# A change to a kernel

A Trainium2 kernel in Tile. Each change is traced through the code before it is run; then its result is given, and at the end why.

## The inputs

From the reference program:

~~~python
D_MODEL = 1024
BATCH = 1
SEQ = 1024
DEPTH = 1
DEC_BATCH = 8
DEC_SEQ = 8
PAST_LEN = 8192
PAGE_SIZE = 128
MIX_WIDTH = D_MODEL
W_A = MIX_WIDTH // 4
W_B = MIX_WIDTH // 4
W_C = MIX_WIDTH // 4
W_D = MIX_WIDTH - W_A - W_B - W_C
CONV_W = 4
RG_HEADS = 4
RG_HD = W_A // RG_HEADS
RG_C = 8.0
SSD_HEAD_DIM = 64
SSD_HEADS = W_B // SSD_HEAD_DIM
SSD_GROUPS = 2
SSD_STATE = 64
SSD_CHUNK = 64
SSD_BC = SSD_GROUPS * SSD_STATE
SSD_CONV_CH = W_B + 2 * SSD_BC
GDN_HEAD_DIM = 64
GDN_HEADS = W_C // GDN_HEAD_DIM
GDN_CHUNK = 64
GDN_CONV_CH = 3 * W_C
S5_GROUP = 16
S5_GROUPS = W_D // S5_GROUP
S5_STATE = 64
ALPHA = (2.0 * DEPTH) ** 0.25
BETA_OUT = (8.0 * DEPTH) ** -0.25
IN_SPLITS = (W_A, W_A,
             SSD_CONV_CH, SSD_HEADS, W_B,
             GDN_CONV_CH, GDN_HEADS, GDN_HEADS, W_C,
             W_D, W_D)
IN_COLS = sum(IN_SPLITS)
kernel_name = "hybrid_rglru_ssd_gdn_s5_step"
F32 = jnp.float32
_first_inputs = setup_inputs
_narrow_inputs = setup_inputs
~~~

The reference program's inputs, by name, type and shape:

~~~text
x_prompt: float32 [1, 1024, 1024]
x_sample: float32 [8, 8, 1024]
cache_rglru_conv: float32 [1, 8, 3, 256]
state_rglru: float32 [1, 8, 256]
cache_ssd_conv: float32 [1, 8, 3, 512]
state_ssd: float32 [1, 8, 4, 64, 64]
cache_gdn_conv: float32 [1, 8, 3, 768]
state_gdn: float32 [1, 8, 4, 64, 64]
state_s5_re: float32 [1, 8, 16, 64]
state_s5_im: float32 [1, 8, 16, 64]
w_in: float32 [1, 1024, 2828]
w_out: float32 [1, 1024, 1024]
ln_g: float32 [1, 1024]
ln_b: float32 [1, 1024]
rg_conv_w: float32 [1, 4, 256]
rg_conv_b: float32 [1, 256]
rg_gate_a_w: float32 [1, 4, 64, 64]
rg_gate_a_b: float32 [1, 256]
rg_gate_x_w: float32 [1, 4, 64, 64]
rg_gate_x_b: float32 [1, 256]
rg_lambda: float32 [1, 256]
ssd_conv_w: float32 [1, 4, 512]
ssd_conv_b: float32 [1, 512]
ssd_dt_bias: float32 [1, 4]
ssd_a_log: float32 [1, 4]
ssd_d: float32 [1, 4]
ssd_norm_w: float32 [1, 256]
gdn_conv_w: float32 [1, 4, 768]
gdn_conv_b: float32 [1, 768]
gdn_dt_bias: float32 [1, 4]
gdn_a_log: float32 [1, 4]
gdn_norm_w: float32 [1, 64]
s5_lambda_re: float32 [1, 16, 64]
s5_lambda_im: float32 [1, 16, 64]
s5_log_dt: float32 [1, 16]
s5_b_re: float32 [1, 16, 64, 16]
s5_b_im: float32 [1, 16, 64, 16]
s5_c_re: float32 [1, 16, 16, 64]
s5_c_im: float32 [1, 16, 16, 64]
s5_d: float32 [1, 256]
s5_glu_w: float32 [1, 256, 256]
s5_glu_b: float32 [1, 256]
~~~

## The kernel

This version passes the check below. Parts that the changes do not touch are left out, as marked.

~~~python
import math
from contextlib import ExitStack
import concourse.bass as bass
import concourse.tile as tile
from concourse import mybir
from concourse._compat import with_exitstack
F32 = mybir.dt.float32
F32R = mybir.dt.float32r
F16 = mybir.dt.float16
BF = mybir.dt.bfloat16
I32 = mybir.dt.int32
AF = mybir.ActivationFunctionType
OP = mybir.AluOpType
AX = mybir.AxisListType.X
PS = bass.MemoryType.PSUM
DR = bass.MemoryType.DRAM
P = 128
NP = 1024
NS = 64
T = NP + NS
CL = NP + 88
SW = CL + 3
NB = 8
ALPHA = 2.0 ** 0.25
BLOCKS = ((0, 320), (320, 704), (704, 1088))
C_AX, C_AG, C_XBC, C_DT, C_BG, C_QKV, C_BD, C_CG, C_DU, C_DG = (
    0, 256, 512, 1024, 1028, 1284, 2052, 2060, 2316, 2572)
def seqs(ap):
    return ap.rearrange("p (b e) -> p b e", e=11)
def toks(ap):
    return ap.rearrange("p (b e) -> p b e", e=8)
@with_exitstack
def hybrid_step(ctx, tc, I, O, dbg=None):
# ... lines 34 to 37 left out
    V = nc.vector
    G = nc.gpsimd
    tt, ts, stt = V.tensor_tensor, V.tensor_scalar, V.scalar_tensor_tensor
    I = {k: v[0] if k not in ("x_prompt", "x_sample") else v for k, v in I.items()}
    con = ctx.enter_context(tc.tile_pool(name="con", bufs=1))
    xp = ctx.enter_context(tc.tile_pool(name="xp", bufs=1))
    wp = ctx.enter_context(tc.tile_pool(name="wp", bufs=4))
    sm = ctx.enter_context(tc.tile_pool(name="sm", bufs=8))
    bp = ctx.enter_context(tc.tile_pool(name="bp", bufs=2))
    cs = ctx.enter_context(tc.tile_pool(name="cs", bufs=6))
    cc = ctx.enter_context(tc.tile_pool(name="cc", bufs=2))
    dp_ = tc.tile_pool(name="dp", bufs=11, reuse_waits="tile")
    dp = dp_.__enter__()
    pg = ctx.enter_context(tc.tile_pool(name="pg", bufs=2, space=PS))
    pm = ctx.enter_context(tc.tile_pool(name="pm", bufs=3, space=PS))
    dr = ctx.enter_context(tc.tile_pool(name="dr", bufs=1, space=DR))
    uid = [0]
    def nm(s):
        uid[0] += 1
        return f"{s}_{uid[0]}"
    def const(shape, dt=F32, name="c"):
        n = nm(name)
        return con.tile(shape, dt, name=n, tag=n)
    def early(shape, dt=F32, name="c"):
        n = nm(name)
        return dp.tile(shape, dt, name=n, tag=n, bufs=1)
    def strip(pool, dt=F32, name="s"):
        return pool.tile([P, SW], dt, name=nm(name), tag="s")
    def tmp(name="t", dt=F32):
        return bp.tile([P, 256], dt, name=nm(name), tag="t")
    def small(shape, dt=F32, name="m"):
        n = 4 * math.prod(shape[1:])
        return sm.tile(shape, dt, name=nm(name), tag="m%d" % n, bufs={144: 5, 72: 1, 64: 4, 48: 2}.get(n, 8))
    banks = {"b": 2, "i": 3, "s": 1}
    turn = [0]
    def bank(name="p", tag="b"):
        if tag == "e":
            tag = "bisibi"[turn[0] % 6]
            turn[0] += 1
        return pm.tile([P, 512], F32, name=nm(name), tag=tag, bufs=banks[tag])
    def run(g):
        for _ in g:
            pass
    def merge(*streams):
        live = [[g, 0.0, w] for g, w in streams]
        while live:
            e = min(live, key=lambda e: e[1] / e[2])
            try:
                c = next(e[0])
                e[1] += c
                yield c
            except StopIteration:
                live.remove(e)
    def dump(name, ap):
        if dbg is not None and name in dbg:
            nc.sync.dma_start(dbg[name], ap)
    def bc(ap, n):
        return ap.unsqueeze(2).to_broadcast([ap.shape[0], ap.shape[1], n])
    def row(a):
        return a.rearrange("(o d) -> o d", o=1)
    xs2 = I["x_sample"].rearrange("b j d -> (b j) d")
    xp2 = I["x_prompt"][0]
    def load_x(i, x):
        n = NS if i == 0 else P
        nc.sync.dma_start(x[:n, :1024], xs2 if i == 0 else xp2[P * (i - 1):P * i])
        return x, n
    w_in = I["w_in"].rearrange("(k p) e -> p k e", p=P)
    lo_eng = [V]
    def load_w(parts, kn=4, pool=None):
        n = sum(b - a for a, b in parts)
        his, los = [], []
        if pool is not None:
            kp = 8 if 8 * n <= SW else 4
            big = [[strip(pool, F32R, name=nm_)[:, :kp * n].rearrange("p (k n) -> p k n", k=kp) for _ in range(8 // kp)] for nm_ in ("wh", "wl")]
        for k0 in range(0, 8, kn):
            wr = wp.tile([P, 536], F32, name=nm("wr"), tag="wr", bufs=2)
# ... lines 114 to 118 left out
            if pool is None:
                hv_, lv = (wp.tile([P, 536], F32R, name=nm(t), tag=t)[:, :kn * n].rearrange("p (k n) -> p k n", k=kn) for t in ("wh", "wl"))
# ... lines 121 to 139 left out
    def add_rows(key, src, n, w):
        rows[key] = at[0]
        G.dma_start(prm[at[0]:at[0] + n, :w], src)
        at[0] += n
# ... lines 144 to 162 left out
    xh = xp.tile([P, 8, T], F32R, name="xh", tag="xh")
    xl = xp.tile([P, 8, T], F32R, name="xl", tag="xl")
    def x_tile(i):
        x, n = load_x(i, strip(cs, name="x"))
        c0 = 0 if i == 0 else NS + P * (i - 1)
        for q in range(2):
            px = bank("px", "e")
            pv = px.rearrange("p (k t) -> p k t", k=4)
            for k in range(4):
                kk = 4 * q + k
                tr(pv[:, k, :n], x[:n, kk * P:(kk + 1) * P], idf[:n, :n])
            act(xh[:, 4 * q:4 * q + 4, c0:c0 + n], pv[:, :, :n], AF.Copy)
            tt(xl[:, 4 * q:4 * q + 4, c0:c0 + n], pv[:, :, :n], xh[:, 4 * q:4 * q + 4, c0:c0 + n].bitcast(F32), OP.subtract)
    pcol = const([P, off[6]], F32, "pcol")
    def columns():
        pps = bank("pps", "e")
        for t in range(6):
            tr(pps[:, off[t]:off[t + 1]], prm[:nrow[t], t * P:(t + 1) * P], idf[:nrow[t], :nrow[t]])
        V.tensor_copy(pcol, pps[:, :off[6]])
        for t0, r0, r1_ in ((0, 0, 5), (2, 0, 5), (4, 0, 5), (0, n768, n768 + 5), (2, n768, n768 + 5), (0, n512, nhalf)):
            z = pcol[:, off[t0]:off[t0 + 2]].rearrange("p (t r) -> p t r", t=2)[:, :, r0:r1_]
            ts(z, z, 0.5, None, op0=OP.mult)
        act(nega, hv[:, 8:16], AF.Exp)
        ts(nega, nega, -1.0, None, op0=OP.mult)
    nega = const([P, 8], F32, "nega")
    tiles_of = {"gdn_conv_w": 6, "ssd_conv_w": 4, "rg_conv_w": 2}
    def col(key, i):
        j, t = divmod(i, tiles_of.get(key, 6))
        c = off[t] + rows[key] + j
        return pcol[:, c:c + 1]
    def cached(key, i):
        c = off[i] + rows[key]
        return pcol[:, c:c + 24].rearrange("p (b e) -> p b e", e=3)
    def gemm_block(w, a, b, evac):
        whi, wlo = w
        ps = pg.tile([P, 512], F32, name=nm("pg"), tag="g")
        o = ps[:, :b - a]
        for k in range(8):
            mm(o, whi[k], xh[:, k, a:b], start=(k == 0), stop=False)
            mm(o, whi[k], xl[:, k, a:b], start=False, stop=False)
            mm(o, wlo[k], xh[:, k, a:b], start=False, stop=(k == 7))
        evac(a, b, o)
    def gemm_ch(c0, evac):
        w = load_w([(c0, c0 + P)])
        for a, b in BLOCKS:
            gemm_block(w, a, b, evac)
            yield 3.7
    flip = [0]
    def copy_out(dst, src):
        flip[0] += 1
        if flip[0] % 4:
            act(dst, src, AF.Copy)
        else:
            V.tensor_copy(dst, src)
    def gemm_strip(c0, key, i, pool):
        s = strip(pool, name="z")
        G.memset(s[:, 0:3], 0.0)
        G.tensor_copy(seqs(s[:, 1027:SW])[:, :, 0:3], cached(key, i))
        def evac(a, b, o):
            if a == 0:
                copy_out(seqs(s[:, 1027:SW])[:, :, 3:11], toks(o[:, :NS]))
                copy_out(s[:, 3:3 + b - NS], o[:, NS:])
            else:
                copy_out(s[:, 3 + a - NS:3 + b - NS], o)
        yield from gemm_ch(c0 + P * i, evac)
        return s
    def conv(s, wkey, bkey, i, nt):
        acc = strip(cc, name="acc")
        act(acc[:, :CL], s[:, :CL], AF.Identity, bias=col(bkey, i), scale=col(wkey, i))
        for j in range(1, 4):
            stt(acc[:, :CL], s[:, j:j + CL], col(wkey, j * nt + i), acc[:, :CL], OP.mult, OP.add)
        return acc
    def keep_tail(s, dst):
        G.tensor_copy(dst[:, 0:3], s[:, 1024:1027])
        G.tensor_copy(dst[:, 3:27].rearrange("p (b e) -> p b e", e=3), seqs(s[:, 1027:SW])[:, :, 8:11])
    def silu_compact(s, acc):
        a0, s0 = seqs(acc[:, NP:CL])[:, :, 3:11], toks(s[:, 0:NS])
        act(s0, a0, AF.Tanh)
        act(s[:, NS:T], acc[:, :NP], AF.Tanh)
        stt(s0, s0, 1.0, a0, OP.add, OP.mult)
        stt(s[:, NS:T], s[:, NS:T], 1.0, acc[:, :NP], OP.add, OP.mult)
    def new_tails():
        return tmp("tails")[:, :162].rearrange("p (t e) -> p t e", e=27)
    def store_tails(gt, nt, oi):
        t = 0
        while t < nt:
            n = min(2, nt - t)
            pt = bank("pt")
            for j in range(n):
                tr(pt[:27, j * P:(j + 1) * P], gt[:, t + j], idf)
            o = tmp("tl")
            copy_out(o[:27, :n * P], pt[:27, :n * P])
            nc.sync.dma_start(O[oi][0, 0, :, t * P:(t + n) * P], o[0:3, :n * P])
            nc.sync.dma_start(O[oi + 8][0].rearrange("b r c -> (b r) c")[:, t * P:(t + n) * P], o[3:27, :n * P])
            t += n
# ... lines 258 to 295 left out
    def rsqrt_fine(o, x, n):
        b = small([P, n], name="b")
        V.tensor_copy(b, x.bitcast(I32))
        ts(b, b, -0.5, 1597463007.0, op0=OP.mult, op1=OP.add)
        y = small([P, n], I32, name="y")
        V.tensor_copy(y, b)
        y = y.bitcast(F32)
        for i in range(4):
            tt(b, y, y, OP.mult)
            tt(b, b, x, OP.mult)
            ts(b, b, -0.5, 1.5, op0=OP.mult, op1=OP.add)
            tt(o if i == 3 else y, y, b, OP.mult)
    ud_d = [dr.tile([P, 8, 136], F32, name=f"dud{i}", tag=f"dud{i}") for i in range(2)]
    def load_s5():
        for i, key in enumerate(("ssd_dt_bias", "gdn_dt_bias", "ssd_a_log", "gdn_a_log", "ssd_d")):
            nc.sync.dma_start(hv[:, 4 * i:4 * i + 4], row(I[key]).to_broadcast([P, 4]))
        for j, key in enumerate(("s5_lambda_re", "s5_lambda_im")):
            nc.sync.dma_start(s5in[:8, j * P:(j + 1) * P], I[key].rearrange("(q g) n -> q (g n)", g=2))
        nc.sync.dma_start(s5in[:8, 256:258], I["s5_log_dt"].rearrange("(q g) -> q g", g=2))
        for j, key in enumerate(("s5_c_re", "s5_c_im")):
            for g in range(2):
                nc.sync.dma_start(s5in[:, 258 + j * P + g * 64:258 + j * P + g * 64 + 64], I[key].rearrange("(q g) i n -> g q i n", g=2)[g])
        nc.sync.dma_start(s5in[:, 514:770], row(I["s5_d"]).to_broadcast([P, 256]))
        for j, key in enumerate(("state_s5_re", "state_s5_im")):
            nc.sync.dma_start(s5in[:64, 770 + j * P:770 + (j + 1) * P], I[key].rearrange("b (q g) n -> (b q) (g n)", g=2))
    def u_tiles():
# ... lines 322 to 334 left out
        for i in range(2):
            nc.sync.dma_start(ud_d[i], us[i])
            U = strip(dp, name="U")[:, :T].rearrange("p (g c) -> p g c", g=8)
# ... lines 338 to 341 left out
    bg_d = dr.tile([9, P, 256], F32, name="bgd", tag="bgd")
    def gemm_tok():
        whi, wlo = load_w([(C_DT, C_DT + 260), (C_BD, C_BD + 8)], 2, cs)
        for i in range(9):
            c0 = 0 if i == 0 else NS + P * (i - 1)
            ps = pg.tile([P, 512], F32, name=nm("pg"), tag="g")
            o = ps[:, :268]
            for k in range(8):
                mm(o, xh[:, k, c0:c0 + P], whi[k], start=(k == 0), stop=False)
                mm(o, xl[:, k, c0:c0 + P], whi[k], start=False, stop=False)
                mm(o, xh[:, k, c0:c0 + P], wlo[k], start=False, stop=(k == 7))
            z = strip(cs, name="bg")
            t, g = z[:, :268], z[:, 268:524]
            act(t, o, AF.Copy)
# ... lines 356 to 360 left out
    def decays(x, bias, na):
        xb = small([P, 9, 4], name="xb")
        tt(xb, x, bias.rearrange("p (o h) -> p o h", o=1).to_broadcast([P, 9, 4]), OP.add)
        d = softplus(xb.rearrange("p a b -> p (a b)"), 36)
        dt = const([P, 9, 4], F32, "dt")
        V.tensor_copy(dt.rearrange("p a b -> p (a b)"), d)
        da = small([P, 9, 4], name="da")
        tt(da, dt, na.rearrange("p (o h) -> p o h", o=1).to_broadcast([P, 9, 4]), OP.mult)
        daf = da.rearrange("p a b -> p (a b)")
        ps = bank("ac")
        mm(ps[:, 4:36], tri, daf[:, 4:36], start=True, stop=True)
        mm(ps[:, 0:4], tris, daf[:, 0:4], start=True, stop=True)
        mm(ps[:, 44:76], ones, daf[:, 4:36], start=True, stop=True)
        mm(ps[:, 40:44], seqm, daf[:, 0:4], start=True, stop=True)
        ac = const([P, 9, 4], F32, "ac")
        acf = ac.rearrange("p a b -> p (a b)")
        V.tensor_copy(acf, ps[:, 0:36])
        nac = const([P, 9, 4], F32, "nac")
        nacf = nac.rearrange("p a b -> p (a b)")
        ts(nacf, acf, -1.0, None, op0=OP.mult)
        ea = const([P, 9, 4], F32, "ea")
        act(ea, ac, AF.Exp)
        el = const([P, 9, 4], F32, "el")
        act(el.rearrange("p a b -> p (a b)"), ps[:, 40:76], AF.Exp)
        ed = const([P, 9, 4], F32, "ed")
        tt(ed.rearrange("p a b -> p (a b)"), ps[:, 40:76], nacf, OP.add)
        act(ed, ed, AF.Exp)
        return dt, ac, nac, ea, el, ed
    def chunk_cols(ti):
        return (0, NS) if ti == 0 else (NS + P * (ti - 1), P)
    magic = 1.5 * 2.0 ** 23
    yd_d = [dr.tile([P, 8, 136], F32, name=f"ydd{i}", tag=f"ydd{i}") for i in range(2)]
    zd_d = [dr.tile([P, T], F32, name=f"zdd{i}", tag=f"zdd{i}") for i in range(2)]
    def s5(dp):
        def dk(name):
            return dp.tile([P, 512], F32, name=nm(name), tag="k", bufs=4)
        def dt_(name):
            return dp.tile([P, 512], F32, name=nm(name), tag="w", bufs=4)
        def cmul(o, a, b, sh, e0=V, e1=V, conj=False):
            n = math.prod(sh)
            d = {1: "p (a) -> p a", 2: "p (a b) -> p a b", 3: "p (a b c) -> p a b c"}[len(sh)]
            kw = dict(zip("abc", sh))
            for j, (u, v, op) in enumerate((((a[0], b[0]), (a[1], b[1]), OP.add if conj else OP.subtract),
                                            ((a[0], b[1]), (a[1], b[0]), OP.subtract if conj else OP.add))):
                x, y = (dt_("cm")[:, :n].rearrange(d, **kw) for _ in range(2))
                e0.tensor_tensor(x, *u, OP.mult)
                e1.tensor_tensor(y, *v, OP.mult)
                e0.tensor_tensor(o[j], x, y, op)
# ... lines 409 to 462 left out
        def pr2(t, a, b):
            return t[:, 0, a:b], t[:, 1, a:b]
# ... lines 465 to 492 left out
        u4 = small([P, 2, 8], name="u4")
        cmul((u4[:, 0], u4[:, 1]), (u2[:, 0], u2[:, 1]), (u2[:, 0], u2[:, 1]), [8])
        u8 = early([P, 2, 8], F32, "u8")
        cmul((u8[:, 0], u8[:, 1]), (u4[:, 0], u4[:, 1]), (u4[:, 0], u4[:, 1]), [8])
        sq = small([P, 2, 8], name="sq")
        tt(sq, u8, u8, OP.mult)
        nr = small([P, 8], name="nr")
        tt(nr, sq[:, 0], sq[:, 1], OP.add)
        ts(nr, nr, -0.5, 1.5, op0=OP.mult, op1=OP.add)
        for j in range(2):
            tt(u8[:, j], u8[:, j], nr, OP.mult)
        ck = dk("ck")
        ctr = ck[:, 0:384].rearrange("p (r m) -> p r m", r=3)
        pc = bank("s5c", "e")
        for j in range(2):
            tr(pc[:, j * P:(j + 1) * P], s5in[:, 258 + j * P:258 + (j + 1) * P], idf)
        V.tensor_copy(ctr[:, 0:2], pc[:, :256].rearrange("p (a b) -> p a b", a=2))
        ts(ctr[:, 2], pc[:, P:256], -1.0, None, op0=OP.mult)
        drow = s5in[:, 514:770]
        kk = dk("kk")
        kst, dm = kk[:, :256], kk[:, 256:]
        G.affine_select(dm.rearrange("p (g i) -> p g i", i=16), drow.rearrange("p (g i) -> p g i", i=16), pattern=[[0, 16], [1, 16]],
                        compare_op=OP.is_equal, fill=0.0, base=112, channel_multiplier=-1)
        kv = kst.rearrange("p (q g i) -> p q g i", q=8, g=2)
        dv = dm.rearrange("p (q g i) -> p q g i", q=8, g=2)
        hin = early([P, 2, 64], F32, "hin")
        ph = bank("hin", "e")
        for j, key in enumerate(("state_s5_re", "state_s5_im")):
            tr(ph[:, j * 64:(j + 1) * 64], s5in[:64, 770 + j * P:770 + (j + 1) * P], idf[:64, :64])
        V.tensor_copy(hin, ph[:, :P].rearrange("p (a b) -> p a b", a=2))
        sf = early([P, 2, 72], F32, "sf")
        cd = dk("cd").rearrange("p (r q g i) -> p r q g i", r=2, q=8, g=2)
        G.memset(cd, 0.0)
        for r_ in range(2):
            for g in range(2):
                sl = slice(g * 64, (g + 1) * 64)
                G.tensor_copy(cd[sl, r_, :, g], ctr[sl, 2 * r_].rearrange("p (q i) -> p q i", i=16))
        def sums(hf):
            q0 = 4 * hf
            ab = strip(dp, name="ab")[:, :1024].rearrange("p (r q s j) -> p r q s j", r=2, q=4, s=8)
            pe = [pwr[:, r_, q0:q0 + 4].unsqueeze(3).to_broadcast([P, 4, 8, 16]) for r_ in range(2)]
            be = [bb[:, r_, q0:q0 + 4].unsqueeze(2).to_broadcast([P, 4, 8, 16]) for r_ in range(2)]
            cmul((ab[:, 0], ab[:, 1]), pe, be, [4, 8, 16])
            abf = ab.rearrange("p r q s j -> p r q (s j)")
            lg = strip(dp, name="lg")[:, :1024].rearrange("p (r q m) -> p r q m", r=2, q=4)
            for r_ in range(2):
                pl = bank("lg", "e")
                for q in range(4):
                    tr(pl[:, q * P:(q + 1) * P], abf[:, r_, q], idf)
                act(lg[:, r_].rearrange("p q m -> p (q m)"), pl, AF.Copy)
            pkk = bank("kst", "e")[:, :P].rearrange("p (q m) -> p q m", q=4)
            for q in range(4):
                for r_ in range(2):
                    mm(pkk[:, q], abf[:, r_, q], cd[:, r_, q0 + q].rearrange("p g i -> p (g i)"), start=(r_ == 0), stop=(r_ == 1))
            tt(kv[:, q0:q0 + 4].rearrange("p q g i -> p q (g i)"), pkk, dv[:, q0:q0 + 4].rearrange("p q g i -> p q (g i)"), OP.add)
            return lg
        def lags(hf):
            tz = strip(dp, name="tz")[:, :1024].rearrange("p (g t i) -> p g t i", g=8, t=8)
            for tp in range(2):
                pt = bank("tz", "e")
                for j in range(4):
                    t = 4 * tp + j
                    mm(pt[:, j * P:(j + 1) * P], wid[:, 16 * (7 - t):16 * (7 - t) + P], kst[:, hf * P:(hf + 1) * P], start=True, stop=True)
                act(tz[:, :, 4 * tp:4 * tp + 4], pt.rearrange("p (t g i) -> p g t i", t=4, g=8), AF.Copy)
            return tz
        def outs(hf):
            q0 = 4 * hf
            lo = strip(dp, name="lo")[:, :1024].rearrange("p (r q t i) -> p r q t i", r=2, q=4, t=8)
            pa = [pwa[:, r_, q0:q0 + 4].unsqueeze(3).to_broadcast([P, 4, 8, 16]) for r_ in range(2)]
            ce = [ctr[:, r_].rearrange("p (q i) -> p q i", i=16)[:, q0:q0 + 4].unsqueeze(2).to_broadcast([P, 4, 8, 16]) for r_ in range(3)]
            n = [4, 8, 16]
            for j, (u, v) in enumerate((((pa[0], ce[0]), (pa[1], ce[1])), ((pa[0], ce[2]), (pa[1], ce[0])))):
                x, y = (dt_("cm").rearrange("p (a b c) -> p a b c", a=4, b=8) for _ in range(2))
                G.tensor_tensor(x, *u, OP.mult)
                G.tensor_tensor(y, *v, OP.mult)
                G.tensor_tensor(lo[:, j], x, y, OP.subtract)
            return lo.rearrange("p r q t i -> p r q (t i)")
        def table(hf):
            q0 = 4 * hf
            tab = strip(dp, name="tab")[:, :1024].rearrange("p (r q c) -> p r q c", r=2, q=4)
            for j in range(2):
                (V if hf == 0 else G).tensor_copy(tab[:, j, :, 0], u8[:, j, q0:q0 + 4])
            s = 1
            while s < P:
                cmul(tuple(tab[:, j, :, s:2 * s] for j in range(2)), tuple(tab[:, j, :, 0:s] for j in range(2)),
                     tuple(tab[:, j, :, s - 1:s].to_broadcast([P, 4, s]) for j in range(2)), [4, s], *((V, V) if hf == 0 else (G, G)))
                s *= 2
            return tab[:, 0], tab[:, 1]
        def half_run(hf, U, lg, lo, tz, tab):
            q0 = 4 * hf
            g_ = strip(dp, name="G")[:, :T].rearrange("p (r q c) -> p r q c", r=2, q=4)
            for q in range(4):
                pv = bank("G", "e")[:, :272].rearrange("p (r c) -> p r c", r=2)
                for r_ in range(2):
                    for g in range(2):
                        mm(pv[g * 64:(g + 1) * 64, r_], lg[:, r_, q, g * 64:(g + 1) * 64], U[:, 2 * q + g], start=True, stop=True)
                act(g_[:, :, q], pv, AF.Copy)
            gp = g_[:, :, :, 8:]
            gd = strip(dp, name="gd")[:, :1024].rearrange("p (r q c) -> p r q c", r=2, q=4)
            cmul((gd[:, 0], gd[:, 1]), tab, (gp[:, 0], gp[:, 1]), [4, P], V, V, conj=True)
            for q in range(4):
                for r_ in range(2):
                    V.tensor_tensor_scan(gd[:, r_, q], mag8[:, q0 + q:q0 + q + 1].to_broadcast([P, P]), gd[:, r_, q], 0.0, OP.mult, OP.add)
            H = strip(dp, name="H")[:, :1096].rearrange("p (r q c) -> p r q c", r=2, q=4)
            V.memset(H[:, :, :, 8:9], 0.0)
            for r_ in range(2):
                V.tensor_copy(H[:, r_, :, 0:8], hin[:, r_].rearrange("p (b q) -> p q b", q=8)[:, q0:q0 + 4])
            cmul((H[:, 0, :, 9:], H[:, 1, :, 9:]), tab, (gd[:, 0], gd[:, 1]), [4, P], V, V)
            for r_ in range(2):
                V.tensor_copy(sf[:, r_, 64 + q0:64 + q0 + 4], H[:, r_, :, 136])
            a8 = tuple(bc(pw[:, r_, 8, q0:q0 + 4], 8) for r_ in range(2))
            hs = dt_("hs")[:, :64].rearrange("p (r q b) -> p r q b", r=2, q=4)
            cmul((hs[:, 0], hs[:, 1]), a8, (H[:, 0, :, 0:8], H[:, 1, :, 0:8]), [4, 8])
            for r_ in range(2):
                tt(sf[:, r_, 0:64].rearrange("p (b q) -> p q b", q=8)[:, q0:q0 + 4], hs[:, r_], g_[:, r_, :, 0:8], OP.add)
            ys = strip(dp, name="ys")[:, :T].rearrange("p (g c) -> p g c", g=8)
            tzf = tz.rearrange("p g t i -> p g (t i)")
            ysv = ys.rearrange("p (q g) c -> p g q c", g=2)
            for q in range(0, 4, 2):
                pv = [bank("y", "e")[:, :272].rearrange("p (q c) -> p q c", q=2) for _ in range(2)]
                for j in range(2):
                    for g2 in range(2):
                        mm(pv[g2][:, j], tzf[:, 2 * (q + j) + g2], U[:, 2 * (q + j) + g2], start=True, stop=False)
                    for r_ in range(2):
                        for g2 in range(2):
                            sl = slice(g2 * 64, (g2 + 1) * 64)
                            mm(pv[g2][:, j], lo[sl, r_, q + j], H[sl, r_, q + j, 0:136], start=False, stop=(r_ == 1))
                for g2 in range(2):
                    act(ysv[:, g2, q:q + 2], pv[g2], AF.Gelu)
            nc.sync.dma_start(yd_d[hf], ys)
            yt = strip(dp, name="yt")[:, :T].rearrange("p (t c) -> p t c", t=8)
            for g in range(8):
                nc.sync.dma_start(yt[g * 16:(g + 1) * 16], yd_d[hf][:, g].rearrange("(t i) c -> i t c", i=16))
            return yt.rearrange("p t c -> p (t c)")
        yield
        U0, U1 = U_
        lg0 = sums(0)
        lg1 = sums(1)
        tab0 = table(0)
        tz0 = lags(0)
        lo0 = outs(0)
        y0 = half_run(0, U0, lg0, lo0, tz0, tab0)
        tab1 = table(1)
        tz1 = lags(1)
        lo1 = outs(1)
        y1 = half_run(1, U1, lg1, lo1, tz1, tab1)
        pt = bank("sf", "e")
        for r_ in range(2):
            tr(pt[:72, r_ * P:(r_ + 1) * P], sf[:, r_], idf)
        o = tmp("sfo")
        V.tensor_copy(o[:72], pt[:72, :256])
        for r_ in range(2):
            nc.sync.dma_start(O[16 + r_][0].rearrange("b (q g) n -> (b q) (g n)", g=2), o[:64, r_ * P:(r_ + 1) * P])
            nc.sync.dma_start(O[8 + r_][0, 0].rearrange("(q g) n -> q (g n)", g=2), o[64:72, r_ * P:(r_ + 1) * P])
        yield
        glu = strip(dp, name="glu")[:, :512].rearrange("p (k f) -> p k f", k=2)
        nc.sync.dma_start(glu, I["s5_glu_w"].rearrange("(k p) f -> p k f", p=P))
        yts = (y0, y1)
        for f in range(2):
            s = strip(dp, name="sg")
            for a, b in BLOCKS:
                pb = bank("glu", "e")
                for k in range(2):
                    mm(pb[:, :b - a], glu[:, k, f * P:(f + 1) * P], yts[k][:, a:b], start=(k == 0), stop=(k == 1))
                act(s[:, a:b], pb[:, :b - a], AF.Tanh, bias=col("s5_glu_b", f), scale=0.5)
            stt(s[:, :T], s[:, :T], 1.0, yts[f], OP.add, OP.mult)
            nc.sync.dma_start(zd_d[f], s[:, :T])
    def gammas(wk, ti, ac, nac, heads, ptag, stag, bufs):
        n = NS if ti == 0 else P
        pr_ = bank("gam", ptag)
        pv = pr_[:n, :4 * n].rearrange("p (h t) -> p h t", h=4)
        neg = negs if ti == 0 else negp
        mm(pv, idb[:n, :n], neg.unsqueeze(1).to_broadcast([n, 4, n]), start=True, stop=False)
        for j, h in enumerate(heads):
            mm(pv[:, j], ac[:n, ti, h:h + 1].to_broadcast([n, n]), idf[:n, :n], start=False, stop=(j == 3), is_transpose=True)
        g = wk.tile([P, 4, P], F32, name=nm("gam"), tag=stag, bufs=bufs)
        for j, h in enumerate(heads):
            act(g[:n, j, :n], pv[:, j], AF.Exp, bias=nac[:n, ti, h:h + 1])
        return g
    def h4(z):
        return z.rearrange("p (h d) -> p h d", h=4)
    HO = (0, 2, 1, 3)
    def norms(tiles):
        ps = bank("ssq")
        pv = ps[:, :36].rearrange("p (c h) -> p c h", h=4)
        for hp, s in enumerate(tiles):
            z = strip(cc, name="sq")
            act(z[:, :T], s[:, :T], AF.Square)
            for ti in range(9):
                c0, n = chunk_cols(ti)
                mm(pv[:, ti, 2 * hp:2 * hp + 2], z[:, c0:c0 + P], half, start=True, stop=True)
        w = small([P, 36], name="ssq")
        ts(w, ps[:, :36], eps6, None, op0=OP.add)
        r = const([P, 9, 4], F32, "rn")
        rsqrt_fine(r.rearrange("p a b -> p (a b)"), w, 36)
        return r
    def gdn(wk, up, q, k, v, rk, rq):
        def r1(name, tag="r", bufs=3):
            return wk.tile([P, 256], F32, name=nm(name), tag=tag, bufs=bufs)
        def f16(name, tag, n, bufs):
            return wk.tile([P, n], F16, name=nm(name), tag=tag, bufs=bufs)
        dt, ac, nac, ea, el, ed = dec_c
        beta = const([P, 9, 4], F32, "beta")
        act(beta, raw[:, :, 4:8], AF.Tanh, scale=0.5)
        ts(beta, beta, 0.5, 0.5, op0=OP.mult, op1=OP.add)
        nea = const([P, 9, 4], F32, "nea")
        ts(nea, ea, -1.0, None, op0=OP.mult)
        rq2 = const([P, 9, 4], F32, "rq2")
        tt(rq2, rq, rq, OP.mult)
        ts(rq2, rq2, 1.0 / 4096, None, op0=OP.mult)
        rq8 = const([P, 9, 4], F32, "rq8")
        ts(rq8, rq, 0.125, None, op0=OP.mult)
        ah, al, tb, yb = (wk.tile([P, 4, P], F16, name=t, tag=t) for t in ("ah", "al", "tb", "yb"))
        for t in (ah, al, tb, yb):
            G.memset(t, 0.0)
        S = const([P, 2, P], F32, "S")
        V.memset(S, 0.0)
        def prep(ti):
            c0, n = chunk_cols(ti)
            c = slice(c0, c0 + n)
            pk = bank("kt", "i")
            for hp in range(2):
                tr(pk[:n, hp * P:(hp + 1) * P], k[hp][:, c], idf)
            for hp in range(2):
                tr(pk[:n, (2 + hp) * P:(3 + hp) * P], v[hp][:, c], idf)
            kh = r1("kh", "kh", 1)
            vt = r1("vt", "vk", 3)
            act(vt[:n], pk[:n, 256:], AF.Copy)
            tt(h4(kh[:n]), h4(pk[:n, :256]), bc(rk[:n, ti], 64), OP.mult)
            yield 0.4
            kd = r1("kd", "vk", 3)
            G.tensor_tensor(h4(kd[:n]), h4(kh[:n]), bc(ed[:n, ti], 64), OP.mult)
            gam = gammas(wk, ti, ac, nac, HO, "i", "g", 2)
            yield 0.6
            pT = bank("khT", "i")
            for hp in range(2):
                tr(pT[:, hp * n:(hp + 1) * n], kh[:n, hp * P:(hp + 1) * P], idf[:n, :n])
            for hp in range(2):
                copy_out(k[hp][:, c], pT[:, hp * n:(hp + 1) * n])
            yield 0.2
            A = wk.tile([P, 4, P], F32, name=nm("A"), tag="g", bufs=2)
            Pm = wk.tile([P, 4, P], F32, name=nm("Pm"), tag="py", bufs=3)
            pb = [bank("kq", "i")[:n, :4 * n].rearrange("p (y z t) -> p y z t", y=2, z=2) for _ in range(2)]
            for y, rhs in enumerate((k, q)):
                for hp in range(2):
                    for hh in range(2):
                        sl = slice(hh * 64, hh * 64 + 64)
                        mm(pb[hh][:, y, hp], k[hp][sl, c], rhs[hp][sl, c], start=True, stop=True)
            yield 1.7
            for hh in range(2):
                for hp in range(2):
                    h = 2 * hp + hh
                    stt(A[:n, 2 * hh + hp, :n], pb[hh][:, 0, hp], beta[:n, ti, h:h + 1], gam[:n, 2 * hh + hp, :n], OP.mult, OP.mult)
                tt(Pm[:n, 2 * hh:2 * hh + 2, :n], pb[hh][:, 1], gam[:n, 2 * hh:2 * hh + 2, :n], OP.mult)
            G.affine_select(A[:n, :, :n], A[:n, :, :n], pattern=[[0, 4], [1, n]], compare_op=OP.not_equal, fill=1.0, base=0, channel_multiplier=-1)
            yield 0.1
            return dict(ti=ti, n=n, c=c, vt=vt, kd=kd, A=A, P=Pm)
        def invert(d):
            n, A = d["n"], d["A"]
            nb = n // 64
            lo, hi = slice(0, 64), slice(64, P)
# ... lines 754 to 759 left out
            def pk(z):
                return z.rearrange("p (h t) -> p h t", h=4)
            def spread(dst, src):
                for s in blocks:
                    V.tensor_copy(dst[s, :, s], src[s])
# ... lines 765 to 767 left out
            X = Y = None
            for l in range(3 if n == NS else 6):
# ... lines 770 to 779 left out
                XY = f16("XY", "XY", 512, 2)
# ... lines 781 to 785 left out
                X, Y = pk(XY[:, :256]), pk(XY[:, 256:])
# ... lines 787 to 799 left out
            Yf = wk.tile([P, 4, P], F32, name=nm("Yf"), tag="py", bufs=3)
# ... lines 801 to 820 left out
        def state(d):
# ... lines 822 to 824 left out
            R = vt
            if not first:
                if ti == 0:
                    KS = [h4(bank("ks", t)[:n, :256]) for t in "sb"]
# ... lines 829 to 834 left out
                    sqm = wk.tile([P, 4, P], F32, name=nm("sqm"), tag="g", bufs=2).rearrange("p h t -> p (h t)").rearrange("p (b e j) -> p b e j", b=8, e=8)
# ... lines 836 to 838 left out
                    for hp in range(2):
                        for y, src in enumerate((k, q)):
                            msk = wk.tile([P, 4, P], F32, name=nm("mk"), tag="g", bufs=2).rearrange("p h t -> p (h t)").rearrange("p (b t) -> p b t", b=8)
# ... lines 842 to 854 left out
                R = r1("R")
# ... lines 856 to 864 left out
            W = r1("W")
            tt(h4(W)[:n], h4(pw_[:n, :256]), bc(beta[:n, ti], 64), OP.mult)
            yield 0.8
            if ti == 0:
                for hp in range(2):
# ... lines 870 to 876 left out
                    for hh in range(2):
                        h = 2 * hp + hh
                        wm = wk.tile([P, 4, P], F32, name=nm("wm"), tag="g", bufs=2).rearrange("p h t -> p (h t)").rearrange("p (b v) -> p b v", b=8)
# ... lines 880 to 927 left out
        def make(ti):
            ds[ti] = yield from prep(ti)
            yield from invert(ds[ti])
        def tail(ti):
            st = state(ds[ti])
            yield next(st)
            if ti:
                yield from finish(ds[ti - 1])
            yield from st
        seq = tuple(range(9))
        yield from make(0)
        for ti, nx in zip(seq, seq[1:] + (None,)):
            if nx is None:
                yield from tail(ti)
                yield from finish(ds[ti])
            else:
                yield from merge((tail(ti), 3.5), (make(nx), 9.0))
        po = tmp("Sout")[:, :P].rearrange("p (z v) -> p z v", z=2)
        for hh in range(2):
# ... lines 947 to 949 left out
    def ssd(wk, up, x, BT, CT):
        def r1(name):
            return wk.tile([P, 256], F32, name=nm(name), tag="b1", bufs=5)
        def g2(name):
            return wk.tile([P, 4, P], F32, name=nm(name), tag="b2", bufs=2)
# ... lines 955 to 963 left out
        def chunk(ti):
# ... lines 965 to 981 left out
            if last:
                yield from finish(*last.pop())
            pcb = [bank("cb0"), bank("cb1")]
            for g in range(2):
                sl = slice(g * 64, g * 64 + 64)
                mm(pcb[g][:n, :n], BT[sl, c], CT[sl, c], start=True, stop=True)
            M = g2("M")
# ... lines 989 to 1074 left out
                pe = bank("els")
                mm(pe[:, 0:8], e, sel0, start=True, stop=True)
                els = small([P, 8], name="els")
                V.tensor_copy(els, pe[:, 0:8])
                bm = g2("bm").rearrange("p h t -> p (h t)").rearrange("p (b n) -> p b n", b=8)
                tt(bm[:NS], bt[:NS, g * 64:g * 64 + 64].unsqueeze(1).to_broadcast([NS, 8, 64]), bc(selq, 64), OP.mult)
                ps = bank("hs")
                mm(ps, xw[:NS, g * P:(g + 1) * P], bm[:NS].rearrange("p b n -> p (b n)"), start=True, stop=True)
                G.tensor_tensor(st[:, g], st[:, g], bc(els, 64), OP.mult)
                tt(st[:, g], st[:, g], ps.rearrange("p (b n) -> p b n", b=8), OP.add)
                nc.sync.dma_start(O[13][0].rearrange("b (g hh) p n -> g (hh p) b n", hh=2)[g], st[:, g])
        for ti in range(9):
            yield from chunk(ti)
        yield from finish(*last.pop())
        pt = bank("hT")
        tr(pt[:, :P], Hs.rearrange("p h d -> p (h d)"), idf)
        o = tmp("ho")
        V.tensor_copy(o[:, :P], pt[:, :P])
        for g in range(2):
            nc.sync.dma_start(O[5][0, 0].rearrange("(g hh) p n -> g (hh p) n", hh=2)[g], o[:, g * 64:(g + 1) * 64])
    def rglru(wk, up, xc, out):
        gw = wk.tile([P, 4, P], F32, name=nm("gw"), tag="b2", bufs=2).rearrange("p (j i) m -> p j i m", j=2)
        G.memset(gw, 0.0)
        for j, key in enumerate(("rg_gate_a_w", "rg_gate_x_w")):
            for i in range(2):
                for hh in range(2):
                    sl = slice(hh * 64, hh * 64 + 64)
                    nc.sync.dma_start(gw[sl, j, i, sl], I[key][2 * i + hh])
        nl = small([P, 2], name="nl")
        ts(nl, pcol[:, rows["rg_lambda"]:rows["rg_lambda"] + off[1] + 1:off[1]], -1.0, None, op0=OP.mult)
        spl = softplus(nl, 2)
        c4 = const([P, 2, 2], F32, "c4")
        ts(c4[:, 0], spl, -4.0, None, op0=OP.mult)
        ts(c4[:, 1], spl, 4.0, None, op0=OP.mult)
        hf = small([P, 2, 9], name="hfin")
        for i in range(2):
            r, g = strip(up, name="r"), strip(up, name="gi")
            for j, dst in enumerate((r, g)):
                for a in range(0, CL, 384):
                    b = min(CL, a + 384)
                    pb = bank("rg")
                    mm(pb[:, :b - a], gw[:, j, i], xc[i][:, a:b], start=True, stop=True)
                    act(dst[:, a:b], pb[:, :b - a], AF.Tanh, bias=col(("rg_gate_a_b", "rg_gate_x_b")[j], i), scale=0.5)
                yield 2.0
            stt(g[:, :CL], g[:, :CL], 1.0, xc[i][:, :CL], OP.add, OP.mult)
            a_ = xc[i]
            act(a_[:, :CL], r[:, :CL], AF.Exp, scale=c4[:, 0, i:i + 1], bias=c4[:, 0, i:i + 1])
            act(r[:, :CL], r[:, :CL], AF.Tanh, scale=c4[:, 1, i:i + 1], bias=c4[:, 1, i:i + 1])
            q = strip(up, name="aq")
            G.tensor_tensor(q[:, :CL], a_[:, :CL], a_[:, :CL], OP.mult)
            stt(r[:, :CL], q[:, :CL], 1.0, r[:, :CL], OP.add, OP.mult)
            act(r[:, :CL], r[:, :CL], AF.Sqrt, scale=0.25)
            tt(g[:, :CL], g[:, :CL], r[:, :CL], OP.mult)
            G.memset(seqs(a_[:, NP:CL])[:, :, 2], 0.0)
            G.tensor_copy(seqs(g[:, NP:CL])[:, :, 2], pcol[:, off[i] + rows["state_rglru"]:off[i] + rows["state_rglru"] + 8])
            V.tensor_tensor_scan(q[:, :CL], a_[:, :CL], g[:, :CL], 0.0, OP.mult, OP.add)
            G.tensor_copy(hf[:, i, 0:1], q[:, NP - 1:NP])
            G.tensor_copy(hf[:, i, 1:9], seqs(q[:, NP:CL])[:, :, 10])
            out.append(q)
            yield 0.1
        pt = bank("hf")
        for i in range(2):
            tr(pt[:9, i * P:(i + 1) * P], hf[:, i], idf)
        o = tmp("hfo")
        V.tensor_copy(o[:9], pt[:9, :256])
        nc.sync.dma_start(O[3][0], o[0:1])
        nc.sync.dma_start(O[11][0], o[1:9])
    U_ = []
    u_run, s5_run = u_tiles(), s5(dp)
    next(u_run)
    next(s5_run)
    run(u_run)
    gemm_tok()
    tri = early([P, P], F32, "tri")
    ts(tri, it, 0, None, op0=OP.is_ge)
    idh = const([P, P], F16, "idh")
    V.tensor_copy(idh, idf)
    idb = const([P, P], BF, "idb")
    V.tensor_copy(idb, idf)
    idp = const([P, 64], F16, "idp")
    for b in range(2):
        V.tensor_copy(idp[b * 64:(b + 1) * 64], idf[b * 64:(b + 1) * 64, b * 64:(b + 1) * 64])
    ones = early([P, P], F32, "ones")
    V.memset(ones, 1.0)
    seqm = early([P, P], F32, "seqm")
    sv = seqm.rearrange("p (b j) -> p b j", j=8)
    ov = ones.rearrange("p (b j) -> p b j", j=8)
    G.affine_select(sv, ov, pattern=[[-8, 16], [0, 8]], compare_op=OP.is_ge, fill=0.0, base=0, channel_multiplier=1)
    G.affine_select(sv, sv, pattern=[[8, 16], [0, 8]], compare_op=OP.is_ge, fill=0.0, base=7, channel_multiplier=-1)
    tris = early([P, P], F32, "tris")
    tt(tris, tri, seqm, OP.mult)
    negp = const([P, P], BF, "negp")
    negs = const([NS, NS], BF, "negs")
    ts(negp, tri, -1.0, 1e30, op0=OP.add, op1=OP.mult)
    ts(negs, tris[:NS, :NS], -1.0, 1e30, op0=OP.add, op1=OP.mult)
    lev = const([P, 6, 64], BF, "lev")
    G.memset(lev, 0.0)
    for l in range(6):
        m = 1 << l
        nb = 64 // (2 * m)
        for b in range(2):
            v = lev[b * 64:(b + 1) * 64, l].rearrange("p (b h i) -> p b h i", h=2, i=m)[:, :, 0]
            G.memset(v, -1.0)
            G.affine_select(v, v, pattern=[[-2 * m, nb], [0, m]], compare_op=OP.is_ge, fill=0.0, base=-m, channel_multiplier=1)
            G.affine_select(v, v, pattern=[[2 * m, nb], [0, m]], compare_op=OP.is_ge, fill=0.0, base=2 * m - 1, channel_multiplier=-1)
    half = const([P, 2], F32, "half")
    V.memset(half, 0.0)
    V.memset(half[:64, 0:1], 1.0)
    V.memset(half[64:, 1:2], 1.0)
    selq = const([NS, NB], F32, "selq")
    V.tensor_copy(selq, seqm[:NS, 0:NS:8])
    sel0 = const([NS, NB], F32, "sel0")
    V.tensor_copy(sel0, idf[:NS, 0:NS:8])
    mexp = const([P, 4], F32, "mexp")
    V.memset(mexp, -0.5)
    next(s5_run)
    columns()
    run(s5_run)
    dec_c = decays(raw[:, :, 8:12], hv[:, 4:8], nega[:, 4:8])
    dec_b = decays(raw[:, :, 0:4], hv[:, 0:4], nega[:, 0:4])
    dp_.__exit__(None, None, None)
    def conv_of(s, wkey, bkey, i, nt, tails, silu=True):
        acc = conv(s, wkey, bkey, i, nt)
        keep_tail(s, tails[:, i])
        if silu:
            silu_compact(s, acc)
        return s if silu else acc
    def conv_in(c0, key, wkey, bkey, i, nt, pool, tails, silu=True):
        s = yield from gemm_strip(c0, key, i, pool)
        return conv_of(s, wkey, bkey, i, nt, tails, silu)
    tails = new_tails()
    z, rn = {}, []
    def in_c():
        for i in (2, 3, 0, 1, 4, 5):
            z[i] = yield from conv_in(C_QKV, "cache_gdn_conv", "gdn_conv_w", "gdn_conv_b", i, 6, cs, tails)
            if i in (1, 3):
                rn.append(norms((z[i - 1], z[i])))
        store_tails(tails, 6, 6)
    run(in_c())
    q, k, v = (z[0], z[1]), (z[2], z[3]), (z[4], z[5])
    up = ctx.enter_context(tc.tile_pool(name="up", bufs=8, reuse_waits="tile"))
    wk = ctx.enter_context(tc.tile_pool(name="wk", bufs=1, reuse_waits="tile"))
    done = set()
    mix = [None] * 8
    def gate(c0, pool):
        g = strip(pool, name="gate")
        def evac(a, b, o):
            act(g[:, a:b], o, AF.Tanh, scale=0.5)
            stt(g[:, a:b], g[:, a:b], 1.0, o, OP.add, OP.mult)
        yield from gemm_ch(c0, evac)
        return g
    def side():
        lo_eng[0] = V
        bw_ = tc.tile_pool(name="bw", bufs=1, reuse_waits="tile")
        bw = bw_.__enter__()
        tails, xc, zb = new_tails(), [], []
        for i in range(2):
            xc.append((yield from conv_in(C_AX, "cache_rglru_conv", "rg_conv_w", "rg_conv_b", i, 2, up, tails, silu=False)))
        store_tails(tails, 2, 2)
        def ahead():
            for i in range(4):
                zb.append((yield from gemm_strip(C_XBC, "cache_ssd_conv", i, up)))
        hA = []
        yield from merge((rglru(bw, up, xc, hA), 30.0), (ahead(), 44.0))
        for i in range(2):
            g = yield from gate(C_AG + P * i, up)
            stt(toks(g[:, :NS]), toks(g[:, :NS]), 0.5, seqs(hA[i][:, NP:CL])[:, :, 3:11], OP.mult, OP.mult)
            stt(g[:, NS:T], g[:, NS:T], 0.5, hA[i][:, :NP], OP.mult, OP.mult)
            mix[i] = g
        tails = new_tails()
        for i in range(4):
            conv_of(zb[i], "ssd_conv_w", "ssd_conv_b", i, 4, tails)
            yield 0.0
        store_tails(tails, 4, 4)
        yield from merge((ssd(bw, up, zb[0:2], zb[2], zb[3]), 40.0), (gates_cd(), 44.0))
        mix[2:4] = zb[0:2]
        bw_.__exit__(None, None, None)
        yield from project()
    gc = [None] * 2
    def gates_cd():
        for i in range(2):
            g = yield from gate(C_DG + P * i, up)
            y = strip(cc, name="yD")
            nc.sync.dma_start(y[:, :T], zd_d[i])
            gv = g[:, :T].rearrange("p (c t) -> p c t", t=8)
            stt(gv, gv, 0.25, y[:, :T].rearrange("p (t c) -> p c t", t=8), OP.mult, OP.mult)
            mix[6 + i] = g
        for i in range(2):
            gc[i] = yield from gate(C_CG + P * i, cc)
    def project():
        xq = ctx.enter_context(tc.tile_pool(name="xq", bufs=2, reuse_waits="tile"))
        woh = xp.tile([P, 8, 1024], F32R, name="woh", tag="xh")
        wol = xp.tile([P, 8, 1024], F32R, name="wol", tag="xl")
        w_out = I["w_out"].rearrange("(k p) e -> p k e", p=P)
        def w_half(e):
            for k_ in range(8):
                tag = ("wr", "wh", "wl", "wr", "wh", "wl", "wh", "wl")[k_]
                wr = wp.tile([P, 536], F32, name=nm("wo"), tag=tag, bufs=2 if tag == "wr" else 4)[:, :512]
                nc.sync.dma_start(wr, w_out[:, k_, e])
                act(woh[:, k_, e], wr, AF.Copy)
                tt(wol[:, k_, e], wr, woh[:, k_, e].bitcast(F32), OP.subtract)
        w_half(slice(0, 512))
        lnp = []
        for key in ("ln_g", "ln_b"):
            t = strip(up, name="ln")[:, :1024]
            nc.sync.dma_start(t, row(I[key]).to_broadcast([P, 1024]))
            lnp.append(t)
        for i in range(9):
            c0, n = chunk_cols(i)
            c = slice(c0, c0 + n)
            y = xq.tile([P, 1024], F32, name=nm("y"), tag="y")
            load_x(i, y)
            while i not in done:
                yield 0.5
            for j in range(2):
                stt(v[j][:, c], v[j][:, c], 1.0, gc[j][:, c], OP.mult, OP.mult)
            mh, ml = [], []
            for k0 in (0, 4):
                h_, l_ = (wp.tile([P, 536], F32R, name=nm(t), tag=t)[:, :4 * n].rearrange("p (k n) -> p k n", k=4) for t in ("wh", "wl"))
                for k_ in range(4):
                    m = (v[k0 + k_ - 4] if k0 + k_ in (4, 5) else mix[k0 + k_])[:, c]
                    act(h_[:, k_], m, AF.Copy)
                    tt(l_[:, k_], m, h_[:, k_].bitcast(F32), OP.subtract)
                    mh.append(h_[:, k_])
                    ml.append(l_[:, k_])
            if i == 0:
                w_half(slice(512, 1024))
            st = small([P, 2, 6], name="bn")
            for hf in range(2):
                ps = pg.tile([P, 512], F32, name=nm("pg"), tag="g")
                e = slice(hf * 512, hf * 512 + 512)
                for k_ in range(8):
                    mm(ps[:n], mh[k_], woh[:, k_, e], start=(k_ == 0), stop=False)
                    mm(ps[:n], mh[k_], wol[:, k_, e], start=False, stop=False)
                    mm(ps[:n], ml[k_], woh[:, k_, e], start=False, stop=(k_ == 7))
                stt(y[:n, e], y[:n, e], ALPHA, ps[:n], OP.mult, OP.add)
                V.bn_stats(st[:n, hf], y[:n, e])
                yield 5.2
            mv = small([P, 2], name="mv")
            V.bn_aggr(mv[:n], st[:n])
            v1 = small([P, 1], name="v1")
            ts(v1[:n], mv[:n, 1:2], 1e-5, None, op0=OP.add)
            rs = small([P, 1], name="rs")
            G.tensor_tensor(rs[:n], v1[:n], mexp[:n, 0:1], OP.pow)
            dst = O[1].rearrange("b j d -> (b j) d") if i == 0 else O[0][0, P * (i - 1):P * i]
            if i < 8:
                nb = small([P, 1], name="nb")
                stt(nb[:n], mv[:n, 0:1], -1.0, rs[:n], OP.mult, OP.mult)
                act(y[:n], y[:n], AF.Identity, bias=nb[:n], scale=rs[:n])
                G.tensor_tensor(y[:n], y[:n], lnp[0][:n], OP.mult)
                G.tensor_tensor(y[:n], y[:n], lnp[1][:n], OP.add)
                nc.sync.dma_start(dst, y[:n])
            else:
                for e in (slice(0, 512), slice(512, 1024)):
                    stt(y[:, e], y[:, e], mv[:, 0:1], lnp[0][:, e], OP.subtract, OP.mult)
                for e in (slice(0, 512), slice(512, 1024)):
                    stt(y[:, e], y[:, e], rs, lnp[1][:, e], OP.mult, OP.add)
                    nc.sync.dma_start(dst[:, e], y[:, e])
    run(merge((gdn(wk, up, q, k, v, *rn), 130.0), (side(), 280.0)))
_INS = ['x_prompt', 'x_sample', 'cache_rglru_conv', 'state_rglru', 'cache_ssd_conv', 'state_ssd', 'cache_gdn_conv',
        'state_gdn', 'state_s5_re', 'state_s5_im', 'w_in', 'w_out', 'ln_g', 'ln_b', 'rg_conv_w', 'rg_conv_b',
        'rg_gate_a_w', 'rg_gate_a_b', 'rg_gate_x_w', 'rg_gate_x_b', 'rg_lambda', 'ssd_conv_w', 'ssd_conv_b',
        'ssd_dt_bias', 'ssd_a_log', 'ssd_d', 'ssd_norm_w', 'gdn_conv_w', 'gdn_conv_b', 'gdn_dt_bias', 'gdn_a_log',
        'gdn_norm_w', 's5_lambda_re', 's5_lambda_im', 's5_log_dt', 's5_b_re', 's5_b_im', 's5_c_re', 's5_c_im',
        's5_d', 's5_glu_w', 's5_glu_b']
def _states(n):
    return [(1, n, 3, 256), (1, n, 256), (1, n, 3, 512), (1, n, 4, 64, 64), (1, n, 3, 768), (1, n, 4, 64, 64), (1, n, 16, 64), (1, n, 16, 64)]
_OUTS = [(1, 1024, 1024), (8, 8, 1024)] + _states(1) + _states(8)
def kernel(**inputs):
    import numpy as _np
    import concourse.bacc as _bacc
    from concourse.bass_utils import run_bass_kernel_spmd as _run
    nc = _bacc.Bacc("TRN2", target_bir_lowering=False, num_devices=1)
    arrays, ins, outs = {}, {}, []
    for name in _INS:
        a = _np.ascontiguousarray(inputs[name])
        arrays[f"in_{name}_dram"] = a
        ins[name] = nc.dram_tensor(f"in_{name}_dram", a.shape, mybir.dt.from_np(a.dtype), kind="ExternalInput").ap()
    for i, shape in enumerate(_OUTS):
        outs.append(nc.dram_tensor(f"out_{i}_dram", shape, F32, kind="ExternalOutput").ap())
# ... lines 1355 to 1359 left out
~~~

## The check

Each version is built for the chip and then run in the instruction-level simulator with its race detector on. The run must end, and the outputs must be finite and agree with the reference within bounds. A version can fail by a data race, a semaphore race, a deadlock, NaN or inf, wrong values, a read of memory that it has not written, or a refusal by the build. The simulator fills memory that was never written with NaN and refuses most reads of bytes that still belong to an earlier tile. Tile gives a tile its slot at its first write; tiles of one tag take their slots in the order in which the code first writes them, while other ready work may be reordered; a deadlock over slots is found when the kernel is built. The race detector takes semaphore waits and drains, with what follows from them, as order. Queue order serves between TensorE's matmuls and transposes, except in the row-tile case below; on another engine it does not order a compute instruction's write after an earlier compute instruction's read, whatever the distance. It also counts as data races, when nothing orders them, two engines on one PSUM bank and 32-partition quadrant, reads included; two matmuls from different row tiles of one tiling mode into one bank and quadrant; and two Pool instructions in which different Q7 cores both read or both write the same 16 partitions, the cores being counted from each operand's start partition. A wait on an engine's compute instruction covers its earlier compute instructions. Most reads of SBUF or PSUM bytes last written under another tensor's name are refused, padding included.

## Change 1, to the kernel above

~~~diff
--- before.py
+++ after.py
@@ -605,6 +605,7 @@
             cmul((hs[:, 0], hs[:, 1]), a8, (H[:, 0, :, 0:8], H[:, 1, :, 0:8]), [4, 8])
             for r_ in range(2):
                 tt(sf[:, r_, 0:64].rearrange("p (b q) -> p q b", q=8)[:, q0:q0 + 4], hs[:, r_], g_[:, r_, :, 0:8], OP.add)
+            yield
             ys = strip(dp, name="ys")[:, :T].rearrange("p (g c) -> p g c", g=8)
             tzf = tz.rearrange("p g t i -> p g (t i)")
             ysv = ys.rearrange("p (q g) c -> p g q c", g=2)
@@ -631,11 +632,11 @@
         tab0 = table(0)
         tz0 = lags(0)
         lo0 = outs(0)
-        y0 = half_run(0, U0, lg0, lo0, tz0, tab0)
+        y0 = yield from half_run(0, U0, lg0, lo0, tz0, tab0)
         tab1 = table(1)
         tz1 = lags(1)
         lo1 = outs(1)
-        y1 = half_run(1, U1, lg1, lo1, tz1, tab1)
+        y1 = yield from half_run(1, U1, lg1, lo1, tz1, tab1)
         pt = bank("sf", "e")
         for r_ in range(2):
             tr(pt[:72, r_ * P:(r_ + 1) * P], sf[:, r_], idf)
@@ -1187,6 +1188,15 @@
     V.tensor_copy(sel0, idf[:NS, 0:NS:8])
     mexp = const([P, 4], F32, "mexp")
     V.memset(mexp, -0.5)
+    z, early_z = {}, (2, 3, 0, 1, 4, 5)
+    def strip_c(i):
+        z[i] = yield from gemm_strip(C_QKV, "cache_gdn_conv", i, cs)
+    next(s5_run)
+    for i in early_z[:0]:
+        run(strip_c(i))
+    next(s5_run)
+    for i in early_z[0:1]:
+        run(strip_c(i))
     next(s5_run)
     columns()
     run(s5_run)
@@ -1203,10 +1213,12 @@
         s = yield from gemm_strip(c0, key, i, pool)
         return conv_of(s, wkey, bkey, i, nt, tails, silu)
     tails = new_tails()
-    z, rn = {}, []
+    rn = []
     def in_c():
         for i in (2, 3, 0, 1, 4, 5):
-            z[i] = yield from conv_in(C_QKV, "cache_gdn_conv", "gdn_conv_w", "gdn_conv_b", i, 6, cs, tails)
+            if i not in z:
+                yield from strip_c(i)
+            conv_of(z[i], "gdn_conv_w", "gdn_conv_b", i, 6, tails)
             if i in (1, 3):
                 rn.append(norms((z[i - 1], z[i])))
         store_tails(tails, 6, 6)
~~~

### Trace

1. The diff, in order.
   - Hunk 1 puts a `yield` in `half_run` after the `sf` updates and before the `ys` strip, which makes `half_run` a generator. It touches no buffer itself.
   - Hunk 2 takes `y0` and `y1` by `yield from`.
   - Hunk 3 adds `z`, `early_z`, `strip_c`, two more `next(s5_run)` and early runs over `early_z[:0]` and `early_z[0:1]`. It touches a `cs` strip (tag `s`, 6 slots), `wp` weight tiles, PSUM `pg` tag `g`, and through `gemm_strip` the tile `pcol`.
   - Hunk 4 replaces `z, rn = {}, []` by `rn = []`, skips strips already in `z`, and calls `conv_of` directly.

2. Hunks 1 and 2: do the return values survive? `half_run` ends with `return yt.rearrange("p t c -> p (t c)")`, and `yield from` delivers that value, so `y0` and `y1` are still APs of `[P, T]`, which `yts = (y0, y1)` needs. Locals such as `g_`, `H` and `tz` live across the pause. The order in which the `dp` strips are first written inside `s5` is unchanged, since a yield only lets outside code in. That closes the value question.

3. The generator stops, counted by hand. The printed stops of `s5` are now: a, the `yield` before `U0, U1 = U_`; b, inside `half_run(0, ...)`; c, inside `half_run(1, ...)`; d, the `yield` before `glu`.
   - The early `next(s5_run)`, before `run(u_run)`, reaches a.
   - The first new `next(s5_run)` reaches b.
   - The loop over `early_z[:0]` runs zero times.
   - The second new `next(s5_run)` reaches c.
   - The loop over `early_z[0:1]` runs once, with i = 2.
   - The old `next(s5_run)` reaches d, then `columns()`, then `run(s5_run)` finishes the GLU.

   The count of stops matches the old meaning: `columns()` still stands between d and the GLU, whose `act(..., bias=col("s5_glu_b", f), ...)` reads `pcol`. If an omitted line of `s5` held another yield, the old code's single `next` before `columns()` would also be shifted. In either case the run of i = 2 stands textually before `columns()`.

4. Python names. `strip_c` closes over `z`, which is assigned in `hybrid_step` before its first use. The `z` inside `columns` is local to that function. `in_c` only reads and indexes `z`. `run(strip_c(i))` exhausts the generator, so `z[2]` is set. No unbound name arises.

5. Slots of `cs`. Before the early strip come the x strips, the four weight strips of `gemm_tok` (n = 268, 8·268 = 2144 > SW = 1115, so kp = 4 and two strips for each of hi and lo) and the `bg` strips. The printed `s5` takes its strips from `dp`, not `cs`. The early strip holds one slot of six. In `in_c`, strips 3, 0, 1, 4, 5 take five more, and the order of first writes is still 2, 3, 0, 1, 4, 5. Six live strips fit six slots. The body of `gemm_tok` is partly left out, but its readers precede this point in the code. No cycle shows.

6. PSUM of the early GEMM. `gemm_block` takes `pg` tag `g` with 2 slots, each evacuated by `copy_out` before reuse. `s5` takes its banks from `pm` by `bank(..., "e")`. Two live tiles never share a bank. Within each block the group starts with `start=(k == 0)` and ends with `k == 7`, as before. `turn` is not advanced by the GEMM, so the bank rotation in `s5` stays as it was.

7. Inputs of the early GEMM. `xh` and `xl` are written by `x_tile` and already read by `gemm_tok`, which runs earlier. `load_w` reads `w_in` from DRAM; part of its body is left out. Those operands have writers.

8. The other operand of `gemm_strip`: does the cache copy have a writer? The line is `G.tensor_copy(seqs(s[:, 1027:SW])[:, :, 0:3], cached(key, i))`. With key `cache_gdn_conv` and i = 2, `cached` returns `pcol[:, c:c + 24]` with `c = off[2] + rows[key]`, viewed as 8 sequences of 3. So 24 columns of `pcol` on 128 partitions are read.
   - `pcol` is declared by `const([P, off[6]], F32, "pcol")`, which writes nothing.
   - Its printed writers are both in `columns()`: `V.tensor_copy(pcol, pps[:, :off[6]])` and then the 0.5 scalings.
   - `columns()` is called only after the old `next(s5_run)`, later in the code than `run(strip_c(2))`.

9. Could the scheduler repair that order? Dependencies are recorded as the code is traced. At the time of the Pool copy `pcol` has no earlier write, so no read-after-write edge exists. The later `V.tensor_copy(pcol, ...)` is a write after that read, and so is made to wait for the copy. The order is thereby fixed the wrong way: the copy always comes first. Filling `prm`, the source rows in SBUF, does not help, since `pcol` gets its bytes only through the transposes in `columns()`.

10. Could those bytes hold something valid from another tile? `con` has one slot and a unique tag for each constant, and `pcol` has no predecessor under its tag. In the passing code `run(in_c())` came after `columns()`, as did every other printed call of `gemm_strip`; here strip 2 alone has been moved ahead. The early read therefore meets unwritten bytes, filled with NaN, at `pcol`'s address.

11. Where it would go if not stopped at once: the 24 sample-cache columns of strip 2 feed `conv`, `silu_compact`, `norms` and the k path of `gdn`, so NaN would reach the sample outputs. The refusal of the read comes before those. A build refusal is a smaller possibility, since the tile receives its slot only at its first write and the read precedes it; the printed lines do not show such a check.

12. Hunk 4, the remainder. `conv_of(z[2], ...)` in `in_c` runs after `columns()`, so its `col(...)` scalars are valid. `tails` is made before it. Strips 3, 0, 1, 4, 5 call `cached` after `columns()` and are sound. `norms` at i = 3 finds `z[2]` and `z[3]`. Nothing further comes from this hunk.

13. Weighing. The slot, bank and generator questions close. One fault stands and is certain on every schedule: the Pool copy in `gemm_strip` for i = 2 reads `pcol` before `columns()` writes it. The forecast is a failure by a read of memory that was never written, with a build refusal or NaN as the less likely ways of reporting the same fault.

Verdict before the run: it reads memory that it has not written, or goes out of bounds (chance of passing: 3 in 100).

### Result

The version read memory that it had not written, or went out of bounds.

~~~text
RuntimeError: Attempt to read data for sbuf tensor pcol_7_117 (id: 14) accessed memory that's uninitialized
~~~

## Trying a fix

Steps 8 to 10 hold: the message's `pcol_7_117` is the tile `pcol`, and the Pool copy of `cached(key, 2)` reads its 24 columns before `columns()` writes them. A repair must trace `columns()` ahead of both early loops, leaving the early strip in place.

~~~diff
--- before.py
+++ after.py
@@ -1193,4 +1193,5 @@
         z[i] = yield from gemm_strip(C_QKV, "cache_gdn_conv", i, cs)
     next(s5_run)
+    columns()
     for i in early_z[:0]:
         run(strip_c(i))
@@ -1199,5 +1200,4 @@
         run(strip_c(i))
     next(s5_run)
-    columns()
     run(s5_run)
     dec_c = decays(raw[:, :, 8:12], hv[:, 4:8], nega[:, 4:8])
~~~

Every `cached` and `col` read is now traced after the writes of `pcol`. `hv` has likely been loaded by then, since `load_s5` also fills `s5in`, which `s5` transposes before its first stop. The bank rotation shifts by one for the second half, but two neighbouring turns never both take tag `s`. Remaining risks are the omitted setup of `prm` and a slot cycle in `cs`; both look small. Chance of passing: 88 in 100.

The patched version passed the check.

The pass confirms the cause, and the patch cures it on the printed lines; the patched version was not run on a chip. It gives up no part of the change: strip 2 still runs early. The try says that a repair "must trace `columns()` ahead of both early loops". That is too strong, because the loop over `early_z[:0]` runs zero times, so a place just before the second loop would do. The body of `load_s5` is printed, but its call and the filling of `prm` are in left-out lines, so the remarks on `hv` and `prm` were inferred; the pass shows that `columns()` finds its inputs written at the new place. The bank rotation shifts earlier than the try says: the moved `columns()` takes its bank at the stop inside `half_run(0, ...)`, so the `y` banks of the first half are shifted too.

## Why change 1 failed

The rule comes from the stated check and the order of the code: most reads of SBUF must follow a write of their bytes, the Pool copy's among them, and a write traced later can only be made to wait for that read. Before the change, each printed run of `gemm_strip` came after `columns()`, which kept its `cached` read behind the writes of `pcol`. A chip would be harmed too (not run): strip 2 would take whatever SBUF held as the convolution history of the eight sample sequences, and k of `gdn` with it.

The trace in hindsight. The forecast was right, by the right cause. Step 8 decided it, by asking who writes the operand of `cached`; step 9 closed the escape that scheduling might reorder the copy. The recounts agree: SW = 1115, 8·268 = 2144, so four weight strips, and six live `cs` strips. The slot count of step 5 and the weight load of step 7 rested on partly left-out bodies, and step 3 counted only the printed stops of `s5`, but its conclusion held with an unseen one too. The result settles the doubt of step 11: the build did not refuse the read, and the report was uninitialized memory and not a NaN downstream. A deadlock over slots is found when the kernel is built, and the failing version reached the simulator, so it had none; the patched version, with strip 2 still early, passed too.

To carry over. When a call is moved earlier, list every operand its helpers read, including small side copies such as `cached`, and find the writer of each one ahead of the new call site. Tile's dependencies follow the order in which the code is traced, so they cannot supply a write that comes later.
